# A change to a kernel

A Trainium2 kernel in raw Bass. Each change is traced through the code before it is run; then its result is given, and at the end why.

## The inputs

From the reference program:

~~~python
D_MODEL = 1024
BATCH = 1
SEQ = 512
DEPTH = 2
DEC_BATCH = 8
DEC_SEQ = 1
PAST_LEN = 2048
PAGE_SIZE = 128
N_HEADS = 8
N_KV_HEADS = 2
KV_GROUP = N_HEADS // N_KV_HEADS
ATTN_WIDTH = D_MODEL // 2
HEAD_DIM = ATTN_WIDTH // N_HEADS
ROPE_THETA = 500000.0
N_IDX_HEADS = 8
IDX_DIM = 64
TOPK_MAX = 256
Q_BLOCK = 128
POOL_WINDOWS = (2, 4, 8, 16)
N_POOL_GROUPS = len(POOL_WINDOWS)
POOL_WIDTH = D_MODEL - ATTN_WIDTH
POOL_GROUP_DIM = POOL_WIDTH // N_POOL_GROUPS
POOL_BUF = max(POOL_WINDOWS) - 1
D_FF = 2816
CONV_WIDTH = 3
RMS_EPS = 1e-6
SPLIT_SIZES = (ATTN_WIDTH, N_KV_HEADS * HEAD_DIM, N_KV_HEADS * HEAD_DIM,
               N_IDX_HEADS * IDX_DIM, IDX_DIM, N_IDX_HEADS, POOL_WIDTH)
IN_WIDTH = sum(SPLIT_SIZES)
kernel_name = "hymba_dsa_pool_convffn_step"
_drawn_inputs = setup_inputs
def setup_inputs(seed: int = 0) -> dict:
    key = jax.random.key(seed)
    ks = jax.random.split(key, 24)
    n_pages = PAST_LEN // PAGE_SIZE
    n_phys = (DEC_BATCH * n_pages * 5) // 4
    f32 = jnp.float32
    nrm = lambda k, shape, s=1.0: jax.random.normal(k, shape, f32) * s
    gain = lambda k: 1.0 + 0.05 * jax.random.normal(k, (DEPTH, D_MODEL), f32)
    page_table = jax.random.permutation(ks[7], n_phys)[:DEC_BATCH * n_pages].reshape(DEC_BATCH, n_pages).astype(jnp.int32)
    return {
        'x_prompt': nrm(ks[0], (BATCH, SEQ, D_MODEL)),
        'x_sample': nrm(ks[1], (DEC_BATCH, DEC_SEQ, D_MODEL)),
        'cache_k': nrm(ks[2], (DEPTH, n_phys, PAGE_SIZE, N_KV_HEADS, HEAD_DIM)),
        'cache_v': nrm(ks[3], (DEPTH, n_phys, PAGE_SIZE, N_KV_HEADS, HEAD_DIM)),
        'cache_idx_k': nrm(ks[4], (DEPTH, n_phys, PAGE_SIZE, IDX_DIM)),
        'state_pool': nrm(ks[5], (DEPTH, DEC_BATCH, POOL_BUF, POOL_WIDTH)),
        'state_conv': nrm(ks[6], (DEPTH, DEC_BATCH, CONV_WIDTH - 1, D_FF)),
        'page_table': page_table,
        'g_pre_mix': gain(ks[8]),
        'w_in': nrm(ks[9], (DEPTH, D_MODEL, IN_WIDTH), D_MODEL ** -0.5),
        'w_pool': nrm(ks[10], (DEPTH, N_POOL_GROUPS, POOL_GROUP_DIM, POOL_GROUP_DIM), POOL_GROUP_DIM ** -0.5),
        'pool_scale': 1.0 + 0.1 * nrm(ks[11], (DEPTH, POOL_WIDTH)),
        'w_out': nrm(ks[12], (DEPTH, D_MODEL, D_MODEL), D_MODEL ** -0.5),
        'g_post_mix': gain(ks[13]),
        'g_pre_ffn': gain(ks[14]),
        'w_gate': nrm(ks[15], (DEPTH, D_MODEL, D_FF), D_MODEL ** -0.5),
        'w_val': nrm(ks[16], (DEPTH, D_MODEL, D_FF), D_MODEL ** -0.5),
        'conv_w': nrm(ks[17], (DEPTH, CONV_WIDTH, D_FF), 0.5),
        'conv_b': nrm(ks[18], (DEPTH, D_FF), 0.02),
        'w_down': nrm(ks[19], (DEPTH, D_FF, D_MODEL), D_FF ** -0.5),
        'g_post_ffn': gain(ks[20]),
    }
def setup_inputs(seed=0):
    import zlib
    import numpy as np
    out = dict(_drawn_inputs(seed))
    spreads = {}
    factors = {'conv_b': 2.801}
    for name, (base, spread) in spreads.items():
        noise = np.random.default_rng([zlib.crc32(name.encode()), seed]).standard_normal(out[name].shape)
        drawn = base * np.exp(spread * noise) if base else spread * noise
        out[name] = __import__('jax').numpy.asarray(drawn.astype(out[name].dtype))
    for name, factor in factors.items():
        out[name] = (out[name] * factor).astype(out[name].dtype)
    return out
~~~

## The kernel

This version passes the check below. Parts that the changes do not touch are left out, as marked.

~~~python
from contextlib import ExitStack
import numpy as np
import concourse.bass as bass
from concourse import mybir
F32 = mybir.dt.float32
BF16 = mybir.dt.bfloat16
F32R = mybir.dt.float32r
I32 = mybir.dt.int32
ALU = mybir.AluOpType
ACT = mybir.ActivationFunctionType
AX = mybir.AxisListType
P = 128
D_MODEL, SEQ, DEPTH, NB = 1024, 512, 2, 8
# ... lines 14 to 18 left out
POOL_BUF = 15
# ... lines 20 to 22 left out
Q0, K0, V0, QI0, KI0, XP0, IN_WIDTH = 0, 512, 640, 768, 1280, 1352, 1864
KD = D_MODEL // P
NF = D_FF // P
TOK = SEQ + NB
# ... lines 27 to 30 left out
KVW = 328
# ... lines 32 to 45 left out
def constants():
    c = np.zeros((P, NCONST), np.float32)
# ... lines 48 to 50 left out
    put("ident", np.eye(P))
    put("ones", 1.0)
    put("eps", EPS)
    pos = np.concatenate([np.arange(SEQ), np.full(NB, PAST)]).astype(np.float32)
    half = 8
    inv = (np.float32(ROPE_THETA) ** (-np.arange(half, dtype=np.float32) / np.float32(half))).astype(np.float32)
    ang = (pos[:, None] * inv[None, :]).astype(np.float32).astype(np.float64)
    cos, sin = np.cos(ang), np.sin(ang)
    ct, st, rot = np.ones((P, TOK)), np.zeros((P, TOK)), np.zeros((P, P))
# ... lines 60 to 68 left out
    cn, sn = np.ones((P, 5, half)), np.zeros((P, 5, half))
# ... lines 70 to 72 left out
    put("cosN", cn.reshape(P, 40))
    put("sinN", sn.reshape(P, 40))
    put("swap", np.eye(P)[(np.arange(P) + 64) % P])
    p, q = np.arange(P)[:, None], np.arange(896)[None, :]
    put("mask", np.where(q <= p + 384, 0.0, NEG))
    r, m = np.arange(P)[:, None], np.arange(P)[None, :]
    put("same", r // NPG == m // NPG)
    put("below", (r // NPG == m // NPG) & (r < m))
    put("newneg", np.where(r % NPG == NPG - 1, 0.0, NEG))
    b8 = np.arange(8)[:, None]
    put("newrow", m == NPG * b8 + NPG - 1, 8)
    put("newto", ((r % NPG == NPG - 1) & (r // NPG == m // 8))[:, :64])
    put("diag", (r // 8 == np.arange(8)[None, :])[:64], 64)
    put("ofrow", m // NPG == b8, 8)
    put("head", r % 8 == np.arange(8)[None, :])
    s = np.arange(P + 2 * (NPP - 1))[None, :]
    put("spread", s == 2 * (NPP - 1) + NPG * (r // NPG) + r % NPG // 8)
    put("iota16", np.arange(16)[None, :])
    put("tok", np.arange(P)[:, None])
    put("edge", np.array([[w / min(t + 1, w) for t in range(POOL_BUF)] for w in WINDOWS]).reshape(1, 60))
    ws = np.zeros((P, 4, 8))
    for b in range(NB):
        for g, w in enumerate(WINDOWS):
            ws[b * POOL_BUF + POOL_BUF - (w - 1):(b + 1) * POOL_BUF, g, b] = 1.0 / w
    put("wsel", ws.reshape(P, 32))
    lo, hi = CO["bits"]
    c.view(np.int32)[:, lo:hi] = 0
    for r in range(PAIRS):
        for i in range(3):
# ... lines 102 to 108 stand in the diff
EVACS = EVAC_DN + KD
NVEC = 124
C_WO, C_GV = 8, 12
C_DN = C_GV + NF
CHUNKS = C_DN + KD
def dmas_before(c):
    return c // 2 + 1
SLOT_DMAS = (dmas_before(CHUNKS - 2), dmas_before(CHUNKS - 1))
# ... lines 117 to 123 stand in the diff
PAGE_PARTS = 4
PART_DIMS = HD // PAGE_PARTS
def build(nc, A, O, scratch, pages):
    ctx = ExitStack()
    class Signal:
        def __init__(self, name, per, first=0):
            self.sem, self.per, self.first = ctx.enter_context(nc.semaphore(name)), per, first
        def __call__(self, rnd, n):
            return self.sem, rnd * self.per + (n + self.first)
    class Steps(Signal):
        def begin(self, rnd):
            self.rnd, self.n = rnd, 0
# ... lines 136 to 142 left out
    with ctx:
# ... lines 144 to 160 left out
        W = sb("W", [P, 2, NF * P])
# ... lines 162 to 164 left out
        NAT = sb("NAT", [P, 5, KVW])
# ... lines 166 to 184 left out
        rstd = sb("rstd", [P, TOK])
# ... lines 186 to 191 left out
        XPb = sb("XPb", [P, 4, POOL_BUF + SEQ])
        XPb_flat = XPb[:, :, :].rearrange("p j t -> p (j t)")
        XS = sb("XS", [P, 4, NB])
# ... lines 195 to 199 left out
        flat = {n: rounded(n, [P, size]) for n, size in
                (("W", 2 * NF * P), ("hT", KD * TOK), ("moR", KD * TOK), ("yR", NF * TOK), ("QZC", 4 * TOK),
                 ("SQ", 4 * TOK), ("XPb", 4 * (POOL_BUF + SEQ)), ("QQ", 8 * TOK), ("SEL", 3 * KEYS_ALL),
# ... lines 203 to 208 left out
        DH = [[[(0, flat["QZC"][:, 0:8 * P], 8)], [(8, flat["QZC"][:, 8 * P:16 * P], 8)],
               [(16, flat["QQ"][:, D_FF:D_FF + 6 * P], 6)]],
              [[(0, flat["XPb"][:, 0:8 * P], 8)], [(8, flat["XPb"][:, 8 * P:16 * P], 8)],
# ... lines 212 to 218 left out
        S, S2, J, J2 = (yR[:, 6144 + 129 * i:6273 + 129 * i] for i in range(4))
# ... lines 220 to 228 left out
        LA = moR[:, 0:4 * 527].rearrange("p (g t) -> p g t", g=4)
        LB = moR[:, 2108:2108 + 3 * 527].rearrange("p (g t) -> p g t", g=3)
# ... lines 231 to 324 left out
        tile_done = Signal("tile_done", TILES, 1)
        evac = Signal("evac", EVACS, 1)
# ... lines 327 to 329 left out
        rot_used = Signal("rot_used", 8)
# ... lines 331 to 346 left out
        cnt_mm = Signal("cnt_mm", COUNTS)
        pick_ready = Signal("pick_ready", 4)
        pick_mm = Signal("pick_mm", 4)
        pos_mm = Signal("pos_mm", 1)
        pos_used = Signal("pos_used", 1)
        hot_low_done = Signal("hot_low_done", 1)
        hot_row_done = Signal("hot_row_done", 1)
        hot_ready = Signal("hot_ready", 1)
        list_mm = Signal("list_mm", 1)
        list_ev = Signal("list_ev", 1)
        list_ready = Signal("list_ready", 1)
        list_out = Signal("list_out", 16)
# ... lines 359 to 365 stand in the diff
        pms_ev = Signal("pms_ev", 1)
        pad_zero = Signal("pad_zero", 2)
        pad_ev = Signal("pad_ev", 2)
        qbz_zero = Signal("qbz_zero", 1)
        qk_mm = Signal("qk_mm", UNITS)
        neg_max = Signal("neg_max", UNITS)
        exp_done = Signal("exp_done", UNITS)
        recip = Signal("recip", 2 * N_HEADS)
        scaled_ready = Signal("scaled_ready", 2 * N_HEADS)
        prob_ready = Signal("prob_ready", UNITS - 2 * N_HEADS)
        pt_mm = Signal("pt_mm", UNITS)
        pt_ev = Signal("pt_ev", UNITS)
# ... lines 378 to 424 left out
        def wait_alone(eng, sem, value):
            eng.wait_ge(sem, value)
            eng.sem_inc(passed[eng.engine].sem, 1)
# ... lines 428 to 430 left out
        def _(sp):
# ... lines 432 to 446 left out
            def layer(l):
                def load(c):
                    if c == 0:
                        dst, src = wslot(0)[:, 0:KD * KVW], A["w_kv"][l]
                    elif c < 7:
                        dst, src = wslot(c)[:, 0:2048], A["w_pairs"][l, c - 1]
                    elif c == 7:
                        dst, src = wslot(c)[:, 0:512], A["w_pools"][l]
                    else:
                        dst, src = wslot(c)[:, 0:2048], A["w_outs"][l, c - C_WO]
                    sp.dma_start(dst, src).then_inc(w_in_slot[c % 2].sem, 16)
                if l:
                    wait_alone(sp, *tile_done(l, -1))
                    load(0)
                    wait_alone(sp, *tile_done(l, 0))
# ... lines 462 to 477 left out
                wait_alone(sp, *tile_done(l, 2))
                load(3)
                pages_back(range(2, PAGE_PARTS))
                wait_alone(sp, *tile_done(l, 4))
                load(4)
                wait_alone(sp, *nat_ready(l, 1))
                for t, name in ((0, "prompt"), (4, "sample")):
                    if t == 0:
                        kvd = [O[f"new_{x}_prompt"][l, 0].rearrange("(t p) n d -> p t (n d)", p=P) for x in "kv"]
                        kid_d = O["new_ik_prompt"][l, 0].rearrange("(t p) d -> p t d", p=P)
                        src = NAT[:, 0:4, :]
                    else:
                        kvd = [O[f"new_{x}_sample"][l, :, 0].rearrange("b n d -> b (n d)") for x in "kv"]
                        kid_d = O["new_ik_sample"][l, :, 0]
                        src = NAT[0:NB, 4, :]
                    at = (lambda a, b: src[:, :, a:b]) if t == 0 else (lambda a, b: src[:, a:b])
                    sp.dma_start(kvd[0], at(0, 128)).then_inc(out_sync.sem, 16)
                    sp.dma_start(kvd[1], at(200, 328)).then_inc(out_sync.sem, 16)
                    sp.dma_start(kid_d, at(128, 192)).then_inc(out_sync.sem, 16)
                for c in (5, 6, 7):
                    wait_alone(sp, *tile_done(l, 2 * (c - 2)))
                    load(c)
                wait_alone(sp, *tile_done(l, PM_T))
                load(8)
                sp.dma_start(O["pool_kept"][l], A["state_pool"][l, :, 1:15, :]
# ... lines 503 to 509 stand in the diff
                load(9)
                for c in (10, 11):
                    wait_alone(sp, *tile_done(l, WO_T + 2 * (c - 9)))
                    load(c)
                def gate_or_value(i, slot, a):
                    d = W[:, slot, 1024 * a:1024 * (a + 1)].rearrange("p (k n) -> p k n", k=KD)
                    w = A[("w_gates", "w_vals")[a]][l]
                    src = w[i] if isinstance(i, int) else w[bass.ds(i, 1)].rearrange("o p n -> p (o n)")
                    sp.dma_start(d, src.rearrange("p (k n) -> p k n", k=KD)
                                 ).then_inc((w_in_slot, w_val_slot)[a][slot].sem, 16)
                def down(m, slot):
                    w = A["w_downs"][l]
                    src = w[m] if isinstance(m, int) else w[bass.ds(m, 1)].rearrange("o p n -> p (o n)")
                    sp.dma_start(wslot(slot)[:, 0:2048], src[:, 0:2048]).then_inc(w_in_slot[slot].sem, 16)
                    sp.dma_start(wslot(slot)[:, 2048:], src[:, 2048:]).then_inc(w_val_slot[slot].sem, 16)
                for i in range(2):
                    wait_alone(sp, *tile_done(l, WO_T + 6 + 2 * i))
                    for a in range(2):
                        gate_or_value(i, i, a)
                with sp.Fori(1, NF // 2) as r:
                    for u in range(2):
                        for a in range(2):
                            wait_alone(sp, *tile_done(l, r * 4 + (GV_T - 4 + 2 * u + a + 1)))
                            gate_or_value(r * 2 + u, u, a)
                for m in range(2):
                    wait_alone(sp, *tile_done(l, DN_T - 2 + 2 * m))
                    down(m, m)
                with sp.Fori(1, KD // 2) as m:
                    for u in range(2):
                        wait_alone(sp, *tile_done(l, m * 2 + (DN_T - 1 + u)))
# ... lines 540 to 555 left out
        def _(gp):
            kv_rows = A["kv_rows"].rearrange("l n c -> (l n) c")
            def cos_part(l, j):
                wait_alone(gp, *evac(l, Q_T - 4 + j + 1))
                wait_alone(gp, *rope_done(l, max(j - 1, 4)))
                nc.gpsimd.tensor_tensor(QC[:, j % 2, :], QZ[:, j % 2, :], cosR, ALU.mult
                                        ).then_inc(qc_ready.sem, 1)
            def pooled(l, g):
                w = WINDOWS[g]
                res = (LA[:, 0], LB[:, 0], LA[:, 2], LB[:, 2])[g]
                edge = const("edge")[:, POOL_BUF * g:POOL_BUF * (g + 1)]
                nc.gpsimd.tensor_tensor(res[:, 15:30], res[:, 15:30], edge, ALU.mult).then_inc(edge_done.sem, 1)
                wait_alone(gp, *edge_done(l, 3 * g + 1))
                nc.gpsimd.tensor_scalar(res[:, 15:527], res[:, 15:527], 1.0 / w, None, ALU.mult
                                        ).then_inc(edge_done.sem, 1)
                nc.gpsimd.tensor_scalar(DIFF[:, g, SEQ:TOK], XS[:, g, :], 1.0 / w - 1.0, None, ALU.mult
                                        ).then_inc(edge_done.sem, 1)
                wait_alone(gp, *edge_done(l, 3 * g + 3))
                nc.gpsimd.tensor_tensor(DIFF[:, g, 0:SEQ], res[:, 15:527], XPb[:, g, 15:527], ALU.subtract
                                        ).then_inc(diff_ready.sem, 1)
                nc.gpsimd.tensor_tensor(DIFF[:, g, SEQ:TOK], DIFF[:, g, SEQ:TOK], prevs_all[:, l, 8 * g:8 * g + 8],
                                        ALU.add).then_inc(diff_ready.sem, 1)
            def add_updates(l, n, f, ks):
                for k in ks:
                    wait_alone(gp, *upd(l, KD * (n - 1) + KD * f + k + 1))
                    nc.gpsimd.tensor_tensor(half(xT[:, k, :], f), half(xT[:, k, :], f), half(mo[:, k, :], f), ALU.add
                                            ).then_inc(x_ready.sem, 1)
            def add_first_half(l, ks):
                for k in ks:
                    wait_alone(gp, *sq_ready[2](l, k + 1))
                    if k >= 2:
                        wait_alone(gp, *sq_first(l, k - 1))
# ... lines 588 to 590 left out
            def layer(l):
                if l == 0:
                    gp.wait_ge(page_ids.sem, 16)
                    wait_alone(gp, w_in_slot[0].sem, 16)
                else:
                    wait_alone(gp, *x_ready(l, KD))
                    wait_alone(gp, *x_odd(l, KD))
                for q in range(PAGE_PARTS):
                    nc.gpsimd.tensor_scalar(part_of[:, q:q + 1], page_of[:, :], float(PAGE_PARTS),
                                            float(l * N_PHYS * PAGE_PARTS + q), ALU.mult, ALU.add
                                            ).then_inc(part_rows.sem, 1)
                for q in range(PAGE_PARTS):
                    wait_alone(gp, *part_rows(l, q + 1))
                    if q >= 2:
                        wait_alone(gp, *pages_out[q - 2](l, 16))
                    nc.gpsimd.indirect_dma_start(
                        STAGE[q % 2], None, page_parts, bass.IndirectOffsetOnAxis(ap=part_of[:, q:q + 1], axis=0)
                    ).then_inc(pages_here[q % 2].sem, 16)
                if l:
# ... lines 610 to 655 stand in the diff
                gp.dma_start(IDX[:, :, :], scratch.rearrange("b (p t) -> p b t", t=2)).then_inc(list_in.sem, 16)
                wait_alone(gp, *list_in(l, 16))
                for j in range(2 * NB):
                    nc.gpsimd.indirect_dma_start(
                        KVG[:, j, :], None, kv_rows,
                        bass.IndirectOffsetOnAxis(ap=IDX[:, j // 2, j % 2:j % 2 + 1], axis=0)).then_inc(kg_in.sem, 16)
                add_updates(l, 1, 0, range(KD))
                add_first_half(l, range(1, 4))
                add_updates(l, 1, 1, range(4))
                add_first_half(l, range(4, KD))
                add_updates(l, 1, 1, range(4, KD))
                def conv_kept(i, u):
                    wait_alone(gp, *gate_ev(l, i + 1))
                    out = CVO[:, i:i + 1, :] if isinstance(i, int) else CVO[:, bass.ds(i, 1), :]
                    nc.gpsimd.tensor_copy(out, G[:, u:u + 1, 512:522]).then_inc(co_ev.sem, 1)
                with gp.Fori(0, NF // 2) as r:
# ... lines 672 to 678 left out
        def _(pe):
            pe.sem_inc(tile_done.sem, 1)
# ... lines 681 to 703 left out
            def along_tokens(l, n, f):
                pe.wait_ge(*col_ready(l, 2 * n + f + 1))
                for c, (a, m) in enumerate(((0, P), (P, P), (2 * P, HT - 2 * P))):
                    last = mm(ps[:, norm_bank(n, f), a:a + m], rcol[:, f, c:c + 1].broadcast_to([P, P]),
                              ident[:, P - m:P], start=True, stop=True)
                last.then_inc(row_mm.sem, 1)
            def arrived(l, c):
                pe.wait_ge(*w_in_slot[c % 2](l, 16 * dmas_before(c)))
            def product(g, lhsT, rhs, nk, extras=None, before=None):
                for k in range(nk):
# ... lines 714 to 718 left out
                    if extras and k % 4 == 3:
                        extras.pop(0)()
                last.then_inc(tile_done.sem, 1)
            def product_in_parts(banks, hi, lo, xhi, xlo, nk, before=None, fs=(0, 1), signal=tile_done):
# ... lines 723 to 731 left out
            def layer(l):
                arrived(l, 0)
                wkv = wslot(0)[:, 0:KD * KVW].rearrange("p (k n) -> p k n", k=KD)
                for t in range(5):
                    m, bank = (P, t) if t < NT else (NB, 6)
                    pe.wait_ge(*evac(l, 0))
# ... lines 738 to 758 left out
                def tile8(g, c, u, rhs=hT, **kw):
                    product(g, lambda k: pair_w(c)[:, k, u * P:(u + 1) * P], rhs, KD, **kw)
                def partner(j):
                    pe.wait_ge(*evac(l, (QI_T if j < 4 else Q_T - 4) + j + 1))
                    if j == 0:
                        pe.wait_ge(*kv_ev(l, 5))
                        pe.wait_ge(*kt_ev(l, 4))
                    elif j == 4:
                        pe.wait_ge(*sT_ev(l, 1))
                        pe.wait_ge(*snew_ready(l, 3))
                    else:
                        pe.wait_ge(*rot_used(l, j))
                    for f in range(2):
                        last = mm(ps[:, 6 + f, 0:HT], const("rot"), QZ[:, j % 2, f * HT:(f + 1) * HT],
                                  start=True, stop=True)
                    last.then_inc(rot_mm.sem, 1)
                for j in range(4):
                    if j % 2 == 0:
                        arrived(l, 1 + j // 2)
                    pe.wait_ge(*(kv_ev(l, 2 + 2 * j) if j < 2 else evac(l, j - 1)))
                    tile8(QI_T + j, 1 + j // 2, j % 2)
                    if j == 1:
# ... lines 781 to 792 left out
                        partner(0)
                    elif j >= 2:
                        partner(j - 1)
                partner(3)
# ... lines 797 to 800 left out
                arrived(l, 3)
                pe.wait_ge(*evac(l, XP_T - 1))
                tile8(XP_T, 3, 0)
# ... lines 804 to 847 left out
                counts = [count(s) for s in range(COUNTS)] + [pick_a, pick_b, pick_c]
                for d in range(24):
# ... lines 850 to 859 left out
                       kiT[rows, 0:P * (t + 1)], start=True, stop=True).then_inc(dot_mm.sem, 1)
                    k = d % KD
                    if k == 0:
                        if t == 2:
                            arrived(l, 4)
                        pe.wait_ge(*evac(l, XP_T + t - 1))
                    for f in range(2):
                        last = mm(ps[:, 2 * (t % 2) + f, 0:HT], pair_w(3 + t // 2)[:, k, t % 2 * P:(t % 2 + 1) * P],
                                  hT[:, k, f * HT:(f + 1) * HT], start=(k == 0), stop=(k == KD - 1))
                    if k == KD - 1:
                        last.then_inc(tile_done.sem, 1)
                    if d == SCORED:
# ... lines 872 to 886 stand in the diff
                    pe.wait_ge(*o_ev(l, 1))
                    wp = wslot(7)[:, 0:512].rearrange("p (g d) -> p g d", g=4)
                    for g in range(4):
                        pe.wait_ge(*evac(l, PM_T + g - 1))
                        pe.wait_ge(*diff_ready(l, 2 * g + 2))
                        mm(ps[:, 3 + 3 * (g % 2), :], wp[:, g, :], DIFF[:, g, 0:SEQ],
                           start=True, stop=True).then_inc(tile_done.sem, 1)
                    pe.wait_ge(*evac(l, PM_T + 3))
                    for g in range(4):
                        last = mm(ps[:, 3, NB * g:NB * (g + 1)], wp[:, g, :], DIFF[:, g, SEQ:TOK], start=True, stop=True)
                    last.then_inc(pms_mm.sem, 1)
# ... lines 898 to 934 left out
                            for t in range(2):
                                last = mm(ps[:, 3, 256 + 8 * b:264 + 8 * b], KVG[:, 2 * b + t, P:2 * P],
                                          pT2[:, t, 8 * b:8 * b + 8], start=False,
                                          stop=(b == NB - 1 and t == 1), skip_group_check=True)
                        if first + n == NB:
                            last.then_inc(so_mm.sem, 1)
                    return go
                picks = {7: pick_d, 14: pool_tiles, 26: sample_scores, 30: sample_probs_turned}
                picks.update({31 + j: sample_values(2 * j, 2) for j in range(4)})
                picks.update({21 + q: (lambda q=q: keys_turned(q)) for q in range(4)})
                def scores(i):
# ... lines 946 to 953 stand in the diff
                        pe.wait_ge(*pad_ev(l, 2))
                    q, keys = qT[:, h % 4, t * P:(t + 1) * P], kPad[h // 4][:, 0:P * (t + 1)]
                    mm(ps[:, i % 3, 0:P * (t + 1)], q, keys, start=True, stop=True).then_inc(qk_mm.sem, 1)
                def turn_probs(i):
                    t = i // N_HEADS
                    pe.wait_ge(*(scaled_ready(l, i + 1) if i < 2 * N_HEADS else prob_ready(l, i + 1 - 2 * N_HEADS)))
                    if i == 1:
                        wait_alone(pe, *pos_used(l, 1))
                    elif i >= 2:
                        pe.wait_ge(*pt_ev(l, i - 1))
                    for kt in range(t + 1):
                        last = turn(ps[:, 4 + i % 2, kt * P:(kt + 1) * P], ARP[i % 4][:, kt * P:(kt + 1) * P], ident)
                    last.then_inc(pt_mm.sem, 1)
                def values(i):
# ... lines 968 to 973 stand in the diff
                    for kt in range(t + 1):
                        last = mm(ps[64 * n:64 * n + 64, 6 + t % 2, j * P:(j + 1) * P],
                                  NAT[:, kt, 200 + 64 * n:264 + 64 * n], ART[:, i % 2, kt * P:(kt + 1) * P],
                                  start=(kt == 0), stop=(kt == t))
                    last.then_inc(pv_mm.sem, 1)
                for i in range(UNITS + 3):
                    if i < UNITS:
                        scores(i)
                    if i in picks:
                        picks[i]()
                    if 2 <= i < UNITS + 2:
# ... lines 985 to 988 left out
                def mixed_out(m, fs=(0, 1), before=None, signal=tile_done):
# ... lines 990 to 997 left out
                for m in range(KD - 2):
                    if m >= 2:
                        pe.wait_ge(*evac(l, WO_T + m - 1))
# ... lines 1001 to 1003 left out
                for m in (KD - 2, KD - 1):
                    pe.wait_ge(*evac(l, WO_T + m - 1))
# ... lines 1006 to 1013 left out
                def gate_or_value(i, u, a, fs=(0, 1), before=None, signal=tile_done, banks=None):
# ... lines 1015 to 1017 left out
                pe.wait_ge(*evac(l, GV_T))
# ... lines 1019 to 1051 left out
                gate_or_value(1, 1, 0, (1,), second_norm_ends, tile_done, gate_banks(1)[0])
                pe.wait_ge(*rstd_ready(l, 4))
                gate_or_value(1, 1, 1, (1,), None, tile_done, gate_banks(1)[1])
# ... lines 1055 to 1066 left out
                def down(m, fs=(0, 1), hook=None, signal=tile_done):
                    def there(k):
# ... lines 1069 to 1078 left out
                    product_in_parts(down_banks(m), upper, lambda k: lower_w(m % 2, k * P, (k + 1) * P),
                                     lambda k: YH[k], lambda k: tile_of("yR", k), NF, there, fs, signal)
                def down_bank_free(m):
# ... lines 1082 to 1085 left out
                    elif m >= 4:
                        pe.wait_ge(*evac(l, EVAC_DN + m - 3))
# ... lines 1088 to 1106 left out
        def _(act):
            for signal in (evac, so_ev):
# ... lines 1109 to 1123 left out
            def rstd_copied(l, n, f):
                act.wait_ge(*row_mm(l, 2 * n + f + 1))
                copy(half(rstd[:, :], f), ps[:, norm_bank(n, f), 0:HT]).then_inc(rstd_ready.sem, 1)
# ... lines 1127 to 1148 left out
            def output_tile(l, n, g, k, banks):
                act.wait_ge(*tile_done(l, g + 1))
                square_free(l, n, 0, k)
                copy(halves(mo[:, k, :]), both(banks))
                nc.scalar.activation(halves(squares_at(n, k)), both(banks), ACT.Square).then_inc(evac.sem, 1)
            def output_half(l, n, g, k, f, banks):
                if f:
                    act.wait_ge(*tile_done(l, g + 1))
# ... lines 1157 to 1162 left out
                if f:
                    last.then_inc(evac.sem, 1)
            def layer(l):
# ... lines 1166 to 1193 left out
                def q_copy(j, g):
                    act.wait_ge(*tile_done(l, g + 1))
                    if j >= 2:
                        act.wait_ge(*rot_mm(l, j - 1))
                        act.wait_ge(*qc_ready(l, j - 1))
                    copy(halves(QZ[:, j % 2, :]), main(g)).then_inc(evac.sem, 1)
                q_copy(0, QI_T)
                q_copy(1, QI_T + 1)
                act.wait_ge(*nat_ready(l, 1))
                for a in range(2):
                    ki2 = copy(kid[:, :, a, :], NAT[:, :, 128:192])
                ki2.then_inc(kid_ready.sem, 1)
                act.wait_ge(*kt_mm(l, 1))
                copy(kiT[:, 0:SEQ], ps[:, 4, :]).then_inc(kt_ev.sem, 1)
                act.wait_ge(*kt_mm(l, 2))
                copy(kT[:, 0:SEQ], ps[:, 5, :]).then_inc(kt_ev.sem, 1)
                act.wait_ge(*kt_mm(l, 3))
                copy(kiT[:, SEQ:TOK], ps[:, 7, 0:NB]).then_inc(kt_ev.sem, 1)
                copy(kT[:, SEQ:TOK], ps[:, 7, 8:8 + NB]).then_inc(kt_ev.sem, 1)
# ... lines 1213 to 1219 stand in the diff
                    copy(XS[:, j, :], X[:, 1, SEQ - HT:HT]).then_inc(evac.sem, 1)
                act.wait_ge(*qib_mm(l, 1))
                act.wait_ge(*qm_zero(l, 1))
                heads = "p b (j two) -> p two j b"
                lo, hi = slice(0, 64), slice(64, 128)
                low = qMs[lo, :, 0:8].rearrange(heads, two=2)
                high = qMs[hi, :, 8:16].rearrange(heads, two=2)
                swapped = ps[:, 6, 0:32].rearrange("p (j b) -> p j b", j=4)
                copy(low[:, 0], qiT[lo, :, SEQ:TOK]).then_inc(qib_ev.sem, 1)
                copy(low[:, 1], swapped[lo]).then_inc(qib_ev.sem, 1)
                copy(high[:, 1], qiT[hi, :, SEQ:TOK]).then_inc(qib_ev.sem, 1)
                copy(high[:, 0], swapped[hi]).then_inc(qib_ev.sem, 1)
                xp_copy(0)
                for d in range(24):
                    n = P * (2 + d // 8)
                    act.wait_ge(*dot_mm(l, d + 1))
                    if d >= 4:
# ... lines 1237 to 1243 stand in the diff
                            nc.scalar.activation(RS[:, 512 * a:512 * a + 512], ps[:, 6 + a, :], ACT.Relu
                                                 ).then_inc(s_relu.sem, 1)
                    elif d == SCORED:
                        act.wait_ge(*sT_mm(l, 2))
                        copy(S[:, 0:P], ps[:, 7, 0:P]).then_inc(sT_ev.sem, 1)
                def keys_padded():
                    act.wait_ge(*pad_zero(l, 2))
# ... lines 1251 to 1260 stand in the diff
                        nc.scalar.activation(hT[:, 4 + g, 0:SEQ], ps[:, 3 + 3 * (g % 2), :], ACT.Copy,
                                             scale=vecs[:, l, 32 + g:33 + g]).then_inc(evac.sem, 1)
                    act.wait_ge(*pms_mm(l, 1))
                    for g in range(4):
                        last = nc.scalar.activation(hT[:, 4 + g, SEQ:TOK], ps[:, 3, NB * g:NB * (g + 1)], ACT.Copy,
                                                    scale=vecs[:, l, 32 + g:33 + g])
                    last.then_inc(pms_ev.sem, 1)
                def sample_queries():
                    act.wait_ge(*rope_done(l, 8))
                    act.wait_ge(*qbz_zero(l, 1))
                    for n, r in enumerate((lo, hi)):
                        for b in range(NB):
# ... lines 1273 to 1300 left out
                for i in range(UNITS + 3):
# ... lines 1302 to 1339 left out
                    elif i in (16, 18, 20, 22):
                        if i == 16:
                            act.wait_ge(*evac(l, WO_T))
# ... lines 1343 to 1352 left out
                def upper_weights(i, r, u, a, first=False):
# ... lines 1354 to 1357 left out
                    if not first:
                        act.wait_ge(*tile_done(l, i * 2 + (GV_T - 4 + a + 1)))
# ... lines 1360 to 1363 left out
                def upper_down_part(m, p):
                    if p == 2:
                        act.wait_ge(*w_val_slot[m % 2](l, 16 * (NF // 2 + m // 2 + 1)))
                    elif p == 0:
                        act.wait_ge(*w_in_slot[m % 2](l, 16 * dmas_before(C_DN + m)))
                        if m < 2:
                            act.wait_ge(*tile_done(l, DN_T - 2 + 2 * m))
# ... lines 1371 to 1381 left out
                for m in range(KD):
                    if m in (2, 4):
                        upper_out(m // 2 + 1)
                    if m < KD - 2:
                        output_tile(l, 1, WO_T + m, m, gate_banks(0)[m % 2])
                def mixed_half(m, f):
                    output_half(l, 1, WO_T + m, m, f, gate_banks(0)[m % 2])
# ... lines 1389 to 1439 left out
                act.wait_ge(*tile_done(l, DN_T))
# ... lines 1441 to 1462 left out
        def _(dve):
# ... lines 1464 to 1501 left out
            def layer(l):
# ... lines 1503 to 1507 left out
                nc.vector.memset(XPb[:, :, 0:POOL_BUF], 0.0)
# ... lines 1509 to 1520 left out
                st.add(tt(cosR, const("cosT"), rstd[:, :], ALU.mult))
                st.add(tt(sinR, const("sinT"), rstd[:, :], ALU.mult))
                dve.wait_ge(*kv_ev(l, 5))
                heads = NAT[:, :, 0:192].rearrange("p t (h d) -> p t h d", h=3)
                x1, x2 = heads[:, :, :, 0:8], heads[:, :, :, 8:16]
                c, s = (const(n).rearrange("p (t i) -> p t i", t=5).unsqueeze(2).broadcast_to([P, 5, 3, 8])
# ... lines 1527 to 1536 left out
                tt(wdiag[:, :, :], WI[0:8, 4, :].unsqueeze(1).broadcast_to([8, NB, 8]),
                   ident[0:8, 0:8].unsqueeze(2).broadcast_to([8, NB, 8]), ALU.mult).then_inc(wd_ready.sem, 1)
                if l:
                    dve.wait_ge(*out_conv(l, 0))
                def rope(j):
# ... lines 1542 to 1544 left out
                    if j < 4:
                        dve.wait_ge(*evac(l, QI_T + j + 1))
                        tt(QC[:, j % 2, :], QZ[:, j % 2, :], cosR, ALU.mult).then_inc(qc_ready.sem, 1)
                    dve.wait_ge(*rot_mm(l, j + 1))
                    tt(halves(TS[:, :]), ps[:, 6:8, 0:HT], halves(sinR), ALU.mult).then_inc(rot_used.sem, 1)
                    dve.wait_ge(*rot_used(l, j + 1))
# ... lines 1551 to 1612 left out
                def count(s):
                    src, n = (S, 1) if s == 0 else (S2, 1 if s == 1 else 3)
                    for i in range(n):
                        last = ts(unread[i], src[:, :], cand(s, i).bitcast(F32) if s else 0.0, None, ALU.is_ge, ALU.add,
# ... lines 1617 to 1637 left out
                def bit_pair(s):
# ... lines 1639 to 1647 left out
                    if s + 1 < COUNTS:
                        then_wait(stt(cands[(s + 1) % 2], bits[:, 3 * s - 3:3 * s], fell, top.broadcast_to([P, 3]),
# ... lines 1650 to 1680 left out
                def rank(n):
                    for _ in range(n):
                        act_on, *at = ranks.pop(0)
# ... lines 1684 to 1686 left out
                for n, step in enumerate(steps):
# ... lines 1688 to 1694 left out
                    for j in ROPES.get(n, ()):
                        rope(j)
                rope(7)
                iota = const("iota16").unsqueeze(1).broadcast_to([P, P, 16])
                def wide(ap):
                    return ap.unsqueeze(2).broadcast_to([P, P, 16])
# ... lines 1701 to 1798 left out
                for k in range(1, KD - 2):
                    if k in (2, 4):
                        lower_out(k // 2 + 1)
                    add_tile_squares(l, 1, k, evac(l, WO_T + k + 1))
# ... lines 1803 to 1845 left out
                def conv_tile(i, u, rnd, first, split_next=True, between=None):
# ... lines 1847 to 1857 left out
                    dve.wait_ge(*tile_done(l, i * 2 + (GV_T + 1)))
# ... lines 1859 to 1863 left out
                    tt(halves(G[:, u, 2:522]), both(banks[0]), halves(rstd[:, :]), ALU.mult).then_inc(gate_ev.sem, 1)
# ... lines 1865 to 1879 left out
                    fs.add(tt(GE[:, u, :], GE[:, u, :], rstd[:, :], ALU.mult))
                    dve.wait_ge(*fs.last())
                    fs.end()
                    dve.wait_ge(*tile_done(l, i * 2 + (GV_T + 2)))
# ... lines 1884 to 1899 left out
                for k in range(1, KD - 2):
                    lower_down(k + 1)
                    add_tile_squares(l, 3, k, evac(l, EVAC_DN + k + 1))
# ... lines 1903 to 1924 left out
def laid_out(x):
    a = {n: np.asarray(v) for n, v in x.items()}
    def by_part(w, n):
        return w.reshape(DEPTH, -1, P, n).transpose(0, 2, 1, 3).reshape(DEPTH, P, -1)
    def columns(v):
        return v.reshape(DEPTH, -1, P).transpose(0, 2, 1)
    out = {"consts": constants(), "page_table": a["page_table"], "state_pool": a["state_pool"],
           "state_conv": a["state_conv"]}
    rows = np.concatenate([a["x_prompt"][0], a["x_sample"][:, 0]])
    out["xT"] = rows.T.reshape(KD, P, TOK).transpose(1, 0, 2)
    out["vecs"] = np.concatenate([columns(a[n]) for n in ("g_pre_mix", "g_post_mix", "g_pre_ffn", "g_post_ffn",
                                                          "pool_scale", "conv_w", "conv_b")], axis=2)
    out["convs"] = a["state_conv"].reshape(DEPTH, 2 * NB, NF, P).transpose(0, 3, 2, 1).reshape(DEPTH, P, NF * 16)
    w = a["w_in"]
# ... lines 1939 to 1945 stand in the diff
    att = wo[:, :512].reshape(DEPTH, 2, 4, HD, D_MODEL).transpose(0, 2, 1, 3, 4).reshape(DEPTH, 512, D_MODEL)
    wo = np.concatenate([att, wo[:, 512:]], axis=1)
    out["w_outs"] = np.stack([by_part(wo[:, :, 256 * c:256 * c + 256], 256) for c in range(4)], axis=1)
    for n in ("gate", "val"):
        out[f"w_{n}s"] = a[f"w_{n}"].reshape(DEPTH, KD, P, NF, P).transpose(0, 3, 2, 1, 4).reshape(DEPTH, NF, P, KD * P)
    out["w_downs"] = a["w_down"].reshape(DEPTH, NF, P, KD, P).transpose(0, 3, 2, 1, 4).reshape(DEPTH, KD, P, NF * P)
    out["idx_pages"] = a["cache_idx_k"].transpose(0, 1, 3, 2)
    kv = [a[n].reshape(DEPTH, N_PHYS * PAGE, P) for n in ("cache_k", "cache_v")]
    out["kv_rows"] = np.concatenate(kv, axis=2)
    return {f"in_{n}": np.ascontiguousarray(v) for n, v in out.items()}
def returned(r):
    rows = r["yT"].transpose(1, 0, 2).reshape(D_MODEL, TOK).T
    pool_p = r["pool_rows"].transpose(0, 3, 2, 1).reshape(DEPTH, 1, POOL_BUF, 512)
    last = r["pool_last"].transpose(0, 3, 2, 1).reshape(DEPTH, NB, 1, 512)
    conv = r["conv_rows"].transpose(0, 3, 2, 1).reshape(DEPTH, 10, D_FF)
    conv_s = np.stack([r["conv_kept"], conv[:, 2:]], axis=2)
    return tuple(np.ascontiguousarray(x) for x in (
        rows[None, :SEQ], rows[SEQ:, None], r["new_k_prompt"], r["new_v_prompt"], r["new_ik_prompt"], pool_p,
        conv[:, None, 0:2], r["new_k_sample"], r["new_v_sample"], r["new_ik_sample"],
        np.concatenate([r["pool_kept"], last], axis=2), conv_s))
def kernel(**inputs):
# ... lines 1967 to 1970 left out
    A = {n[3:]: nc.dram_tensor(n, a.shape, mybir.dt.from_np(a.dtype), kind="ExternalInput").ap()
# ... lines 1972 to 1978 left out
~~~

## The check

Each version is built for the chip and then run in the instruction-level simulator with its race detector on. The run must end, and the outputs must be finite and agree with the reference within bounds. A version can fail by a data race, a semaphore race, a deadlock, NaN or inf, wrong values, a read of memory that it has not written, or a refusal by the build. The simulator fills memory that was never written with NaN and refuses most reads of bytes that still belong to an earlier tile.

## Change 1, to the kernel above

~~~diff
--- before.py
+++ after.py
@@ -102,7 +102,7 @@
             c.view(np.int32)[:, lo + 3 * r + i] = (i + 1) << 2 * (PAIRS - 1 - r)
     c.view(np.int32)[:, lo + 3 * PAIRS] = 1 << 2 * PAIRS
     return c
-QI_T, XP_T, Q_T, PM_T, WO_T, GV_T = 0, 4, 8, 12, 16, 24
+QI_T, XP_T, Q_T, XP_LAST, PM_T, WO_T, GV_T = 0, 4, 7, 11, 12, 16, 24
 DN_T = GV_T + 2 * NF
 TILES = DN_T + KD
 EVAC_DN = GV_T
@@ -117,7 +117,7 @@
 UNITS = NT * N_HEADS
 COUNTS = 2 + PAIRS
 SCORED = 10
-ROPES = {16: (4,), 18: (5,), 19: (6,)}
+ROPES = {14: (4,), 16: (5,), 18: (6,)}
 HEADS = (0, 4, 1, 5, 2, 6, 3, 7)
 DVE_STEPS = 193
 SPLITS = 2 * NF + 3 * KD
@@ -359,7 +359,7 @@
         list_in = Signal("list_in", 16)
         kg_in = Signal("kg_in", 16 * 16)
         tables = Signal("tables", 0)
-        sums_ready = Signal("sums_ready", 9)
+        sums_ready = Signal("sums_ready", 12)
         edge_done = Signal("edge_done", 12)
         diff_ready = Signal("diff_ready", 8)
         pms_mm = Signal("pms_mm", 1)
@@ -503,7 +503,7 @@
                              ).then_inc(out_sync.sem, 16)
                 sp.dma_start(O["conv_kept"][l], A["state_conv"][l, :, 1, :]
                              ).then_inc(out_sync.sem, 16)
-                wait_alone(sp, *sums_ready(l, 5))
+                wait_alone(sp, *sums_ready(l, 8))
                 sp.dma_start(O["pool_rows"][l], XPb[:, :, SEQ:SEQ + POOL_BUF]).then_inc(out_sync.sem, 16)
                 sp.dma_start(O["pool_last"][l], XS[:, :, :]).then_inc(out_sync.sem, 16)
                 wait_alone(sp, *pms_mm(l, 1))
@@ -610,46 +610,52 @@
                     wait_alone(gp, *tile_done(l, 0))
                 nc.gpsimd.memset(qM, 0.0).then_inc(qm_zero.sem, 1)
                 wait_alone(gp, *rstd_ready(l, 2))
-                for j in range(4):
-                    wait_alone(gp, *evac(l, XP_T + j + 1))
+                def normed(j):
+                    wait_alone(gp, *evac(l, (XP_T + j if j < 3 else XP_LAST) + 1))
                     nc.gpsimd.tensor_tensor(XPb[:, j, POOL_BUF:], XPb[:, j, POOL_BUF:], rstd[:, 0:SEQ], ALU.mult
                                             ).then_inc(sums_ready.sem, 1)
-                nc.gpsimd.tensor_tensor(XS[:, :, :], XS[:, :, :],
-                                        rstd[:, SEQ:TOK].unsqueeze(1).broadcast_to([P, 4, NB]), ALU.mult
-                                        ).then_inc(sums_ready.sem, 1)
-                wait_alone(gp, *sums_ready(l, 5))
+                def add_shifted(out, src, a, by, there):
+                    wait_alone(gp, *sums_ready(l, there))
+                    nc.gpsimd.tensor_tensor(out[:, :, a:527], src[:, :, a:527], src[:, :, a - by:527 - by], ALU.add
+                                            ).then_inc(sums_ready.sem, 1)
+                for j in range(3):
+                    normed(j)
                 wait_alone(gp, *sT_mm(l, 1))
                 for q in range(2, PAGE_PARTS):
                     wait_alone(gp, *pages_out[q](l, 16))
-                nc.gpsimd.tensor_tensor(LA[:, :, 1:527], XPb[:, :, 1:527], XPb[:, :, 0:526], ALU.add
-                                        ).then_inc(sums_ready.sem, 1)
-                wait_alone(gp, *sums_ready(l, 6))
-                nc.gpsimd.tensor_tensor(LB[:, :, 3:527], LA[:, 1:4, 3:527], LA[:, 1:4, 1:525], ALU.add
-                                        ).then_inc(sums_ready.sem, 1)
-                wait_alone(gp, *sums_ready(l, 7))
-                nc.gpsimd.tensor_tensor(LA[:, 2:4, 7:527], LB[:, 1:3, 7:527], LB[:, 1:3, 3:523], ALU.add
-                                        ).then_inc(sums_ready.sem, 1)
-                wait_alone(gp, *sums_ready(l, 8))
-                nc.gpsimd.tensor_tensor(LB[:, 2, 15:527], LA[:, 3, 15:527], LA[:, 3, 7:519], ALU.add
-                                        ).then_inc(sums_ready.sem, 1)
+                add_shifted(LA[:, 0:3], XPb[:, 0:3], 1, 1, 3)
+                add_shifted(LB[:, 0:2], LA[:, 1:3], 3, 2, 4)
+                add_shifted(LA[:, 2:3], LB[:, 1:2], 7, 4, 5)
                 wait_alone(gp, *dot_acc(l, 24))
                 nc.gpsimd.memset(qbz, 0.0).then_inc(qbz_zero.sem, 1)
                 for n in range(2):
                     nc.gpsimd.memset(kPad[n], 0.0).then_inc(pad_zero.sem, 1)
                 for j in range(4, 8):
                     cos_part(l, j)
+                normed(3)
+                nc.gpsimd.tensor_tensor(XS[:, :, :], XS[:, :, :],
+                                        rstd[:, SEQ:TOK].unsqueeze(1).broadcast_to([P, 4, NB]), ALU.mult
+                                        ).then_inc(sums_ready.sem, 1)
                 if l == 0:
                     wait_alone(gp, const_in.sem, 32)
                     wait_alone(gp, prev_ev.sem, 1)
-                wait_alone(gp, *sums_ready(l, 9))
+                wait_alone(gp, *sums_ready(l, 8))
                 pooled(l, 0)
                 wait_alone(gp, tables.sem, 1)
                 wait_alone(gp, *hot_low_done(l, 1))
                 nc.gpsimd.tensor_tensor(OB[:, :, 0, :], OB[:, :, 1, :],
                                         phys[:, :, :].rearrange("p b j -> p (b j)").unsqueeze(2).broadcast_to([P, P, 16]),
                                         ALU.mult).then_inc(hot_row_done.sem, 1)
-                for g in range(1, 4):
+                for g in range(1, 3):
                     pooled(l, g)
+                add_shifted(LA[:, 3:4], XPb[:, 3:4], 1, 1, 8)
+                add_shifted(LB[:, 2:3], LA[:, 3:4], 3, 2, 9)
+                add_shifted(LA[:, 3:4], LB[:, 2:3], 7, 4, 10)
+                wait_alone(gp, *sums_ready(l, 11))
+                nc.gpsimd.tensor_tensor(LB[:, 2, 15:527], LA[:, 3, 15:527], LA[:, 3, 7:519], ALU.add
+                                        ).then_inc(sums_ready.sem, 1)
+                wait_alone(gp, *sums_ready(l, 12))
+                pooled(l, 3)
                 wait_alone(gp, *list_ready(l, 1))
                 gp.dma_start(scratch.rearrange("b (h i) -> h b i", h=16), ixi[:, :, :]).then_inc(list_out.sem, 16)
                 wait_alone(gp, *list_out(l, 16))
@@ -872,15 +878,17 @@
                         scores_by_page()
                     elif d > SCORED:
                         counts.pop(0)()
-                for j in range(4):
-                    if j % 2 == 0:
+                for j in range(1, 4):
+                    if j % 2:
                         arrived(l, 5 + j // 2)
                     pe.wait_ge(*evac(l, Q_T + j - 1))
-                    tile8(Q_T + j, 5 + j // 2, j % 2, extras=counts)
-                    if j >= 1:
-                        partner(3 + j)
-                partner(7)
-                pe.wait_ge(*rot_used(l, 8))
+                    tile8(Q_T + j, 5 + j // 2, (j - 1) % 2, extras=counts)
+                    partner(3 + j)
+                pe.wait_ge(*evac(l, XP_LAST - 1))
+                def last_pick_and_partner():
+                    counts.pop(0)()
+                    partner(7)
+                tile8(XP_LAST, 6, 1, extras=[last_pick_and_partner])
                 def pool_tiles():
                     arrived(l, 7)
                     wait_alone(pe, *list_ev(l, 1))
@@ -946,8 +954,8 @@
                     t, h = i // N_HEADS, HEADS[i % N_HEADS]
                     if t == 0:
                         pe.wait_ge(*rope_done(l, 5 + h % 4))
-                    if i == 0:
-                        pe.wait_ge(*evac(l, PM_T))
+                    if i in (0, 2):
+                        pe.wait_ge(*evac(l, XP_LAST if i == 0 else PM_T))
                     if i >= 3:
                         pe.wait_ge(*neg_max(l, i - 2))
                     if i == 0:
@@ -968,6 +976,8 @@
                     t = i // N_HEADS
                     n, j = divmod(HEADS[i % N_HEADS], 4)
                     pe.wait_ge(*pt_ev(l, i + 1))
+                    if i == 0:
+                        pe.wait_ge(*rot_used(l, 8))
                     if i % N_HEADS == 0 and t >= 2:
                         pe.wait_ge(*pms_ev(l, 1))
                         pe.wait_ge(*o_ev(l, t - 1))
@@ -1213,7 +1223,7 @@
                 q_copy(2, QI_T + 2)
                 q_copy(3, QI_T + 3)
                 def xp_copy(j):
-                    act.wait_ge(*tile_done(l, XP_T + j + 1))
+                    act.wait_ge(*tile_done(l, (XP_T + j if j < 3 else XP_LAST) + 1))
                     X = ps[:, 2 * (j % 2):2 * (j % 2) + 2, :]
                     copy(XPb[:, j, POOL_BUF:POOL_BUF + HT], X[:, 0, 0:HT])
                     copy(XPb[:, j, POOL_BUF + HT:], X[:, 1, 0:SEQ - HT])
@@ -1237,7 +1247,10 @@
                         act.wait_ge(*dot_acc(l, d - 3))
                     nc.scalar.activation(RB[:, d % 4, 0:n], ps[:, 4 + d % 2, 0:n], ACT.Relu).then_inc(dot_relu.sem, 1)
                     if d % KD == KD - 1:
-                        xp_copy(1 + d // KD)
+                        if d < 23:
+                            xp_copy(1 + d // KD)
+                        else:
+                            q_copy(4, Q_T)
                     if d == 7:
                         for a in range(2):
                             act.wait_ge(*sdot_mm(l, 2 + a))
@@ -1251,10 +1264,11 @@
                     for n in range(2):
                         r = slice(64 * n, 64 * n + 64)
                         copy(kPad[n][r, :], kT[r, 0:SEQ]).then_inc(pad_ev.sem, 1)
-                for j in range(4):
+                for j in range(1, 4):
                     q_copy(4 + j, Q_T + j)
                     if j == 2:
                         keys_padded()
+                xp_copy(3)
                 def pool_out():
                     for g in range(4):
                         act.wait_ge(*tile_done(l, PM_T + g + 1))
@@ -1939,7 +1953,8 @@
     cols = np.concatenate([np.arange(K0, K0 + 128), np.arange(KI0, KI0 + 72), np.arange(V0, V0 + 128)])
     out["w_kv"] = by_part(w[:, :, cols], KVW)
     heads = [np.arange(Q0 + 256 * n + HD * j, Q0 + 256 * n + HD * j + HD) for j in range(4) for n in range(2)]
-    order = np.concatenate([np.arange(QI0, QI0 + 512), np.arange(XP0, XP0 + 512)] + heads).reshape(6, 256)
+    order = np.concatenate([np.arange(QI0, QI0 + 512), np.arange(XP0, XP0 + 384)] + heads
+                           + [np.arange(XP0 + 384, XP0 + 512)]).reshape(6, 256)
     out["w_pairs"] = np.stack([by_part(w[:, :, c], 256) for c in order], axis=1)
     out["w_pools"] = a["w_pool"].transpose(0, 2, 1, 3).reshape(DEPTH, P, 512)
     wo = a["w_out"]
~~~

### Trace

1. The hunks in order.
 - Tile numbers: `Q_T` 8 to 7, new `XP_LAST` 11; `XP_T`, `PM_T` and later ones stay.
 - `ROPES` moves ropes 4, 5, 6 from DVE steps 16, 18, 19 to 14, 16, 18.
 - `sums_ready` goes from 9 to 12 a layer.
 - SP waits `sums_ready` 8 before storing `XPb` and `XS`.
 - GpSimd: three pool tiles are normed early, the fourth and `XS` late; sums in `LA`/`LB` are split.
 - PE: the closing loop runs j = 1..3 over chunks 5 and 6, then `XP_LAST`, banks 2-3, with one extra.
 - PE: `scores` waits evac at i 0 and 2; `values(0)` takes the `rot_used` 8 wait.
 - ACT: `q_copy(4)` moves to d = 23, `xp_copy(3)` after the queries.
 - Host: `w_pairs` column order.

2. Weight layout. The new order is 512 QI columns, 384 XP columns, 512 Q columns, then 128 XP columns, cut into six pairs. Chunk c holds pair c - 1 (`A["w_pairs"][l, c - 1]`). So chunk 3 = XP0, XP1; chunk 4 = XP2, Q0; chunk 5 = Q1, Q2; chunk 6 = Q3, XP3.

3. Do the tiles inside the dot loop match? `pair_w(3 + t // 2)` with `t % 2`: t = 1 gives chunk 3 half 1 (XP1, tile 5); t = 2 gives chunk 4 half 0 (XP2, tile 6), with `arrived(l, 4)`; t = 3 gives chunk 4 half 1, which is Q0, tile 7 = `Q_T`. The ACT consumes tile 7 by `q_copy(4, Q_T)` at d = 23, waiting `tile_done(l, 8)`. This matches.

4. The closing loop by hand, from `tile8(Q_T + j, 5 + j // 2, (j - 1) % 2, extras=counts)`.
 - j = 1: tile 8, chunk 5 + 0 = 5, half 0. That is Q1. `if j % 2: arrived(l, 5 + j // 2)` waits for chunk 5.
 - j = 2: tile 9, chunk 5 + 1 = 6, half 1. By step 2 that is XP3, not Q2, which sits in chunk 5 half 1. j is even, so no `arrived` runs.
 - j = 3: tile 10, chunk 6, half 0. That is Q3, and `arrived(l, 6)` is waited only here.
 - `XP_LAST`: chunk 6, half 1, XP3.
 So tile 9 takes half 1 of the wrong chunk, and chunk 5 half 1 is never read.

5. Is the read of tile 9 ordered against the DMA that fills chunk 6? Chunk 6 goes to slot 0 (`w_in_slot[c % 2]`). SP runs `for c in (5, 6, 7): wait_alone(sp, *tile_done(l, 2 * (c - 2))); load(c)`. For c = 6 that is `tile_done(l, 8)`, met when tiles 0..7 are done. So the DMA into slot 0 may be issued as soon as tile 7 ends, and runs beside tiles 8 and 9. The PE's waits before tile 9 are `evac(l, 8)` (from `Q_T + j - 1`), the `arrived(l, 5)` on `w_in_slot[1]`, the count extras and those of `partner(4)`: `evac(l, 8)`, `sT_ev`, `snew_ready`. Among the printed ones none follows from `w_in_slot[0]` reaching chunk 6's value of 16 * `dmas_before(6)` = 64.

6. Could another engine pass that order on? The printed waits on `w_in_slot` elsewhere are the GpSimd's first 16 in layer 0 and the ACT's for down weights, both far away. SP itself does not wait for load 6 to land; it goes on to `tile_done(l, 10)`. The Trainium skill's page on DMA says that only the full semaphore increment shows that the data has landed. `pair_w` and the body of `product` are partly left out, but the call passes no `before`, and the old loop called `arrived` explicitly for every new chunk. So tile 9's weight loads read slot 0 while the DMA may be writing it, with no edge either way. This is a data race. If the DMA lands in time the values are wrong instead: query tile 9 then holds XP3's projection.

7. Chunk frees. Chunk 7 overwrites slot 1 after `tile_done(l, 10)`, tiles 0..9, while tile 8 is its last reader: safe. Chunk 8 waits `tile_done(l, 12)`, which covers tiles 10 and 11, so it does not overwrite chunk 6 early.

8. Does the count list run out in `counts.pop(0)()`? The constant `1 << 2 * PAIRS` in int32 beside the 2-bit fields suggests PAIRS = 15, though its line is left out; then COUNTS = 17 and there are 20 entries. d = 11..23 pops 13, three tiles pop 6, leaving one for the last extra. At k = 7 of `XP_LAST` the list is empty. Consistent.

9. Can the ropes deadlock? Before `partner(4)`, 13 + 2 = 15 entries are popped, against 17 before; rope 4 stands after step 14, against 16. `partner(5)` follows 17 entries and rope 5 stands at 16; `partner(6)` follows 19 and rope 6 stands at 18. The offsets keep their old relation. `cos_part` needs `dot_acc` 24 beforehand; where DVE accumulates dots among steps is left out.

10. GpSimd sums. Three norms give 3, `LA` 4, `LB` 5, `LA[2]` 6, `normed(3)` 7, `XS` 8. Then 9, 10, 11 and 12 for group 3. The waits 3, 4, 5, 8, 9, 10, 11, 12 name each preceding producer, and the shifts 1, 2, 4, 8 with starts 1, 3, 7, 15 match the old sums. `pooled(3)` reads `LB[:, 2]` after 12. SP's 8 covers `XPb` and `XS`. `normed(3)` waits `evac(l, 12)`, produced by `xp_copy(3)`, whose tile does not depend on GpSimd's later work.

11. PSUM. `xp_copy(3)` reads banks 2-3, where tile 7 was; `XP_LAST` starts after `evac(l, 10)`, so tiles 0..9 are out. `scores(0)` and `scores(1)` use banks 0 and 1 after `evac(l, 11)`; `scores(2)` uses bank 2 after `evac(l, 12)`. `values(0)` writes bank 6 only after `rot_used` 8. These hold.

12. Weighing. The unsynchronised slot 0 read for tile 9 in step 5 is met first, in layer 0, whatever the timing, since the detector looks for a missing order. The wrong query weights of step 4 are certain too, but appear only in the comparison of outputs. The forecast is a data race between the load of chunk 6 and the PE's read in tile 9.

Verdict before the run: it fails with a data race (chance of passing: 3 in 100).

### Result

The version failed with a data race.

~~~text
RaceCondition: Single-core race (core 0)
READ(W) without proper synchronization with prior op WRITE(W) that updates w_in_slot0 to 64, but this READ only waited on w_in_slot0 >= 48. The prior op is SDMA packets on HWDGE queue of SP (qSPDynamicHW) engines 0,1,2,3,4,5,6,7,8,9,10,11,12,13,14,15 (#33 on engine 0).
Prior Instruction I-127 :  SP DMACopy out=[dt.float32@W_set:[[5632, 128], [1, 2048]]] in=[dt.float32@in_w_pairs_set+1310720:[[2048, 128], [1, 2048]]] queue=qSPDynamicHW mode=Copy oob_is_err=True cce_op=AluOpType.bypass single_packet=False ant_dge_precooked=True  update:S[w_in_slot0]+=16
Current Instruction I-1646 :  PE Matmult wait:S[evac]>=9 out=[dt.float32@ps_set+1024:[[4096, 128], [1, 260]]] in=[dt.float32@hT_set:[[4160, 128], [1, 260]], dt.float32@W_set+128:[[5632, 128], [1, 128]]] start_tensor_calc=True stop_tensor_calc=False tile_size=(128, 128) tile_position=(0, 0) 
~~~

## Trying a fix

Step 4 finds the wrong chunk index and step 5 the missing order. I-127 is the load of chunk 6 that takes `w_in_slot0` to 64; I-1646, with `evac` >= 9 and `W_set+128`, is tile 9 reading half 1 after `w_in_slot0` >= 48 only.

~~~diff
--- before.py
+++ after.py
@@ -883,5 +883,5 @@
                         arrived(l, 5 + j // 2)
                     pe.wait_ge(*evac(l, Q_T + j - 1))
-                    tile8(Q_T + j, 5 + j // 2, (j - 1) % 2, extras=counts)
+                    tile8(Q_T + j, 5 + (j - 1) // 2, (j - 1) % 2, extras=counts)
                     partner(3 + j)
                 pe.wait_ge(*evac(l, XP_LAST - 1))
~~~

Tiles 8, 9 and 10 now read chunk 5 halves 0 and 1 and chunk 6 half 0, as the host packs them. `arrived` covers chunk 5 at j = 1 and chunk 6 at j = 3, and chunk 7 replaces slot 1 only after tile 9. Signal counts stay. The remaining risk is a fault hidden behind the race: rope 4 at step 14 against `dot_acc` 24, or the longer use of `LA` and `LB`, where other users are left out. Chance of passing: 75 in 100.

The patched version failed with a data race.

~~~text
RaceCondition: Single-core race (core 0)
WRITE(moR) without proper synchronization with prior op WRITE(moR) which is Activation instruction #120, but this WRITE is only synchronized with Activation instructions through #103.
Prior Instruction I-8011 : ACT Activation wait:S[recip]>=6 out=[dt.float32@moR_set+1581:[[4160, 128], [1, 128]]] in=[dt.float32@moR_set+1581:[[4160, 128], [1, 128]], 0, dt.float32@att_set+6:[[16, 128], [1, 1]], 0] func=ActivationFunctionType.Copy  update:S[scaled_ready]++1
Current Instruction I-660 :  PL TensorTensor out=[dt.float32@moR_set+1582:[[4160, 128], [1, 526]]] in=[dt.float32@XPb_set+1582:[[2108, 128], [1, 526]], dt.float32@XPb_set+1581:[[2108, 128], [1, 526]]] op=AluOpType.add  update:S[sums_ready]++1
~~~

### A second try, on top of the first

The chunk 6 race is gone, so the first try was right; the change hid a second fault. `moR_set+1582` is `LA[:, 3, 1]` (3 * 527 + 1), and the inputs are `XPb[:, 3]`: I-660 is the late `add_shifted(LA[:, 3:4], ...)`. I-8011 scales a probability row of 128 elements at 1581 on ACT, likely `ARP[1]` for unit 5. Before the change row 3 was dead from `sums_ready` 9, ahead of `pad_zero`; now it is written after `pooled(2)`, with attention running. Group 3 needs a row that attention leaves alone. `LB[:, 2]` was already held until `pooled(3)`; `LA[:, 2]` holds the result of group 2 and is free once `diff_ready` reaches 6. Waiting for ACT instead would leave the sums and later probabilities overwriting each other.

~~~diff
--- before.py
+++ after.py
@@ -649,9 +649,10 @@
                 for g in range(1, 3):
                     pooled(l, g)
-                add_shifted(LA[:, 3:4], XPb[:, 3:4], 1, 1, 8)
-                add_shifted(LB[:, 2:3], LA[:, 3:4], 3, 2, 9)
-                add_shifted(LA[:, 3:4], LB[:, 2:3], 7, 4, 10)
+                wait_alone(gp, *diff_ready(l, 6))
+                add_shifted(LA[:, 2:3], XPb[:, 3:4], 1, 1, 8)
+                add_shifted(LB[:, 2:3], LA[:, 2:3], 3, 2, 9)
+                add_shifted(LA[:, 2:3], LB[:, 2:3], 7, 4, 10)
                 wait_alone(gp, *sums_ready(l, 11))
-                nc.gpsimd.tensor_tensor(LB[:, 2, 15:527], LA[:, 3, 15:527], LA[:, 3, 7:519], ALU.add
+                nc.gpsimd.tensor_tensor(LB[:, 2, 15:527], LA[:, 2, 15:527], LA[:, 2, 7:519], ALU.add
                                         ).then_inc(sums_ready.sem, 1)
                 wait_alone(gp, *sums_ready(l, 12))
~~~

The late sums no longer touch row 3, and `diff_ready` 6 orders their first write after the last read of row 2 in `pooled(2)`. That count is reached by GpSimd's own earlier work, so it cannot deadlock; the `sums_ready` counts stay. The result still ends in `LB[:, 2]`, which `pooled(3)` reads. The main risk is a left-out user of row 2 that waits only for `diff_ready` 6, or another buffer reused on the old order. Chance of passing: 77 in 100.

The patched version passed the check.

The run confirms both patches together: chunks 5, 5, 6 for tiles 8 to 10, and row 2 of `LA` as scratch for group 3. The patched version was not run on a chip. The patch cures both faults and keeps the late fourth pool tile. Its wait for `diff_ready` 6 is one increment past the last read of row 2, which 5 marks. `ARP[1]` stays an inference from left-out lines.

## Why change 1 failed

The first fault is decided by a rule of the DMA page of the Trainium skill: only the full semaphore increment shows landed data. In the passing kernel j ran 0..3, so each chunk's wait fell on its first tile and the half was `j % 2`. On a chip this would do harm even with the DMA landed: the query tile would hold XP3's projection (not run).

The second fault has its own rule: storage that two users share at different times needs an order between the first user's last access and the second user's first write. The printed chain gave it before: GpSimd issued the sums on row 3 before `pad_zero`, `keys_padded` waited for `pad_zero`, and PE's `scores` waited for `pad_ev`; the links from there to ACT's write of the probabilities are left out. Moving group 3's sums behind `pooled(2)` took them out of that chain.

The trace in hindsight. Step 4 decided the first fault, by running j = 1..3 and finding chunk 6 half 1 at j = 2; steps 5 and 6 then found no wait for the chunk's full count. The message settled the doubt about `pair_w` and the left-out body of `product`. Step 10 checked the counts and shifts of the sums, but not whether row 3 of `LA` was still theirs so late; step 11 made that kind of check for PSUM only. The first race hid this second fault until it was mended. Steps 8 and 9 lean on left-out lines: the passing run shows that the list of counts suffices and that the ropes do not deadlock, while PAIRS = 15 itself stays unprinted. The comparison of outputs that would show the wrong query weights of step 4 was not reached by a run, and they are gone from the patched version, which reads chunk 5 half 1 for tile 9.

To carry over. When a loop's start index shifts, recompute for every trip the buffer, the half and the trip on which its arrival wait runs, and check that each buffer's first read follows its own DMA's full semaphore count. When work is moved later, check also who else uses its scratch storage by then.
